# A change to a kernel

A Trainium2 kernel in Tile for eight cores. Each change is traced through the code before it is run; then its result is given, and at the end why.

## The reference

~~~python
import math
import jax, jax.numpy as jnp
from jax import lax
import numpy as np
D_MODEL = 1024
BATCH = 1
SEQ = 512
DEPTH = 2
N_MIXERS = 2
N_HEADS = 16
A_LATENT = 128
A_VHEAD = 64
IDX_HEADS = 8
IDX_DIM = 64
TOPK_MAX = 256
Q_BLOCK = 128
B_KV_HEADS = 2
B_HEAD_DIM = 64
WINDOW = 128
D_FF = ((8 * D_MODEL + 3 * 256 - 1) // (3 * 256)) * 256
REL_BUCKETS = 32
REL_MAX_DIST = 128
EPS = 1e-6
A_SIZES = [N_HEADS * A_LATENT, A_LATENT, IDX_HEADS * IDX_DIM, IDX_DIM, IDX_HEADS]
A_IN = sum(A_SIZES)
B_SIZES = [N_HEADS * B_HEAD_DIM, B_KV_HEADS * B_HEAD_DIM, B_KV_HEADS * B_HEAD_DIM]
B_IN = sum(B_SIZES)
N_A_LAYERS = (DEPTH + 1) // 2
N_B_LAYERS = DEPTH // 2
kernel_name = "hybrid_dsa_swa_sink_t5bias_swiglu"
def _split(proj, sizes):
    offs, o = [], 0
    for s in sizes[:-1]:
        o += s
        offs.append(o)
    return jnp.split(proj, offs, axis=-1)
def rms_norm(x, g):
    xf = x.astype(jnp.float32)
    y = xf * lax.rsqrt(jnp.mean(xf * xf, axis=-1, keepdims=True) + EPS)
    return (y * g.astype(jnp.float32)).astype(x.dtype)
def rel_bucket(rel):
    n = jnp.maximum(rel, 0)
    max_exact = REL_BUCKETS // 2
    nf = jnp.maximum(n, max_exact).astype(jnp.float32)
    large = max_exact + (jnp.log(nf / max_exact) / math.log(REL_MAX_DIST / max_exact)
                         * (REL_BUCKETS - max_exact)).astype(jnp.int32)
    large = jnp.minimum(large, REL_BUCKETS - 1)
    return jnp.where(n < max_exact, n, large)
def dsa_mixer(h, w_in, latent_g, w_uv, w_out, rel_bias):
    B, T, _ = h.shape
    H, R = N_HEADS, A_LATENT
    k_sel = min(TOPK_MAX, T // 4)
    nblk = T // Q_BLOCK
    q_lat, c_kv, q_idx, k_idx, w_idx = _split(h @ w_in, A_SIZES)
    q_lat = q_lat.reshape(B, T, H, R)
    q_idx = q_idx.reshape(B, T, IDX_HEADS, IDX_DIM)
    c_kv = rms_norm(c_kv, latent_g)
    w_idx = w_idx * (IDX_HEADS ** -0.5)
    def to_blocks(a):
        return jnp.moveaxis(a.reshape((B, nblk, Q_BLOCK) + a.shape[2:]), 1, 0)
    s_pos = jnp.arange(T)
    def block(args):
        i, qlb, qib, wib = args
        t_pos = i * Q_BLOCK + jnp.arange(Q_BLOCK)
        dots = jnp.einsum('bqjd,bsd->bqjs', qib, k_idx) * (IDX_DIM ** -0.5)
        score = jnp.einsum('bqj,bqjs->bqs', wib, jax.nn.relu(dots)).astype(jnp.float32)
        causal = s_pos[None, :] <= t_pos[:, None]
        score = jnp.where(causal[None], score, -jnp.inf)
        _, idx = lax.top_k(score, k_sel)
        valid = idx <= t_pos[None, :, None]
        kv = jax.vmap(lambda c, ix: c[ix])(c_kv, idx)
        logits = jnp.einsum('bqhr,bqkr->bhqk', qlb, kv).astype(jnp.float32) * (R ** -0.5)
        bias = rel_bias[rel_bucket(t_pos[None, :, None] - idx)]
        logits = logits + jnp.transpose(bias, (0, 3, 1, 2)).astype(jnp.float32)
        logits = jnp.where(valid[:, None], logits, -jnp.inf)
        p = jax.nn.softmax(logits, axis=-1).astype(kv.dtype)
        return jnp.einsum('bhqk,bqkr->bqhr', p, kv)
    o = lax.map(block, (jnp.arange(nblk), to_blocks(q_lat), to_blocks(q_idx), to_blocks(w_idx)))
    o = jnp.moveaxis(o, 0, 1).reshape(B, T, H, R)
    o = jnp.einsum('bthr,hrd->bthd', o, w_uv).reshape(B, T, H * A_VHEAD)
    return o @ w_out
def swa_mixer(h, w_in, b_in, sinks, w_out, b_out, rel_bias):
    B, T, _ = h.shape
    W, G, KV, Dh = WINDOW, N_HEADS // B_KV_HEADS, B_KV_HEADS, B_HEAD_DIM
    nb = T // W
    q, k, v = _split(h @ w_in + b_in, B_SIZES)
    q = q.reshape(B, nb, W, KV, G, Dh)
    k = k.reshape(B, nb, W, KV, Dh)
    v = v.reshape(B, nb, W, KV, Dh)
    def with_prev(a):
        prev = jnp.pad(a, ((0, 0), (1, 0), (0, 0), (0, 0), (0, 0)))[:, :-1]
        return jnp.concatenate([prev, a], axis=2)
    kk, vv = with_prev(k), with_prev(v)
    logits = jnp.einsum('bnqkgd,bnskd->bnkgqs', q, kk).astype(jnp.float32) * (Dh ** -0.5)
    rel = (W + jnp.arange(W))[:, None] - jnp.arange(2 * W)[None, :]
    in_win = (rel >= 0) & (rel < W)
    key_exists = (jnp.arange(nb)[:, None] * W + jnp.arange(2 * W)[None, :] - W) >= 0
    mask = in_win[None] & key_exists[:, None, :]
    bias = rel_bias[rel_bucket(rel)].reshape(W, 2 * W, KV, G)
    logits = logits + jnp.transpose(bias, (2, 3, 0, 1)).astype(jnp.float32)
    logits = jnp.where(mask[None, :, None, None], logits, -jnp.inf)
    sink = jnp.broadcast_to(sinks.reshape(KV, G)[None, None, :, :, None, None].astype(jnp.float32),
                            logits.shape[:-1] + (1,))
    p = jax.nn.softmax(jnp.concatenate([logits, sink], axis=-1), axis=-1)[..., :-1]
    o = jnp.einsum('bnkgqs,bnskd->bnqkgd', p.astype(vv.dtype), vv)
    return o.reshape(B, T, N_HEADS * Dh) @ w_out + b_out
def swiglu(h, w_gate_up, w_down):
    g, u = jnp.split(h @ w_gate_up, 2, axis=-1)
    return (jax.nn.silu(g) * u) @ w_down
def setup_float32(seed: int = 0) -> dict:
    key = jax.random.key(0)
    ks = jax.random.split(key, 20)
    f = jnp.float32
    def w(k, shape, fan_in):
        return jax.random.normal(k, shape, f) * (fan_in ** -0.5)
    def gain(k, shape):
        return 1.0 + 0.02 * jax.random.normal(k, shape, f)
    return {
        "x": jax.random.normal(ks[0], (BATCH, SEQ, D_MODEL), f),
        "rel_bias": 0.5 * jax.random.normal(ks[1], (REL_BUCKETS, N_HEADS), f),
        "attn_norm": gain(ks[2], (DEPTH, D_MODEL)),
        "ffn_norm": gain(ks[3], (DEPTH, D_MODEL)),
        "final_norm": gain(ks[4], (D_MODEL,)),
        "a_w_in": w(ks[5], (N_A_LAYERS, D_MODEL, A_IN), D_MODEL),
        "a_latent_norm": gain(ks[6], (N_A_LAYERS, A_LATENT)),
        "a_w_uv": w(ks[7], (N_A_LAYERS, N_HEADS, A_LATENT, A_VHEAD), A_LATENT),
        "a_w_out": w(ks[8], (N_A_LAYERS, N_HEADS * A_VHEAD, D_MODEL), N_HEADS * A_VHEAD),
        "b_w_in": w(ks[9], (N_B_LAYERS, D_MODEL, B_IN), D_MODEL),
        "b_b_in": 0.02 * jax.random.normal(ks[10], (N_B_LAYERS, B_IN), f),
        "b_sinks": 0.5 * jax.random.normal(ks[11], (N_B_LAYERS, N_HEADS), f),
        "b_w_out": w(ks[12], (N_B_LAYERS, N_HEADS * B_HEAD_DIM, D_MODEL), N_HEADS * B_HEAD_DIM),
        "b_b_out": 0.02 * jax.random.normal(ks[13], (N_B_LAYERS, D_MODEL), f),
        "ffn_w_gate_up": w(ks[14], (DEPTH, D_MODEL, 2 * D_FF), D_MODEL),
        "ffn_w_down": w(ks[15], (DEPTH, D_FF, D_MODEL), D_FF),
    }
def reference_float32(x, rel_bias, attn_norm, ffn_norm, final_norm,
              a_w_in, a_latent_norm, a_w_uv, a_w_out,
              b_w_in, b_b_in, b_sinks, b_w_out, b_b_out,
              ffn_w_gate_up, ffn_w_down):
    for layer in range(DEPTH):
        j = layer // N_MIXERS
        h = rms_norm(x, attn_norm[layer])
        if layer % N_MIXERS == 0:
            x = x + dsa_mixer(h, a_w_in[j], a_latent_norm[j], a_w_uv[j], a_w_out[j], rel_bias)
        else:
            x = x + swa_mixer(h, b_w_in[j], b_b_in[j], b_sinks[j], b_w_out[j], b_b_out[j], rel_bias)
        h = rms_norm(x, ffn_norm[layer])
        x = x + swiglu(h, ffn_w_gate_up[layer], ffn_w_down[layer])
    return rms_norm(x, final_norm)
_drawn_inputs = setup_float32
def setup_float32(seed=0):
    import zlib
    import numpy as np
    out = dict(_drawn_inputs(seed))
    spreads = {}
    factors = {'ffn_norm': 2.842,
     'final_norm': 8.289,
     'a_latent_norm': 6.796,
     'b_b_in': 21.914,
     'b_sinks': 31.51,
     'b_b_out': 18.451}
    for name, (base, spread) in spreads.items():
        noise = np.random.default_rng([zlib.crc32(name.encode()), seed]).standard_normal(out[name].shape)
        drawn = base * np.exp(spread * noise) if base else spread * noise
        out[name] = __import__('jax').numpy.asarray(drawn.astype(out[name].dtype))
    for name, factor in factors.items():
        out[name] = (out[name] * factor).astype(out[name].dtype)
    return out
def setup_inputs():
    return {k: jnp.asarray(v).astype(jnp.bfloat16) for k, v in setup_float32(0).items()}
def reference(**inputs):
    out = reference_float32(**{k: v.astype(jnp.float32) for k, v in inputs.items()})
    return jax.tree.map(lambda v: v.astype(jnp.bfloat16), out)
~~~

## The kernel

This version passes the check below. Parts that the changes do not touch are left out, as marked.

~~~python
import ml_dtypes
import numpy as np
import concourse.bass as bass
from concourse import mybir
G8 = [list(range(8))]
BF = mybir.dt.bfloat16
F32 = mybir.dt.float32
AF = mybir.ActivationFunctionType
ALU = mybir.AluOpType
AX = mybir.AxisListType
NEG = -1e30
DFF_C = 352
EPS = 1e-6
# ... lines 14 to 61 left out
class Plan:
    LAT = 0.16
    def __init__(self, slots):
        self.eng = {}
# ... lines 66 to 70 left out
    def add(self, gen, at=0.0, prio=None, first=None):
        self.run_list.append([gen, first, at, prio or (lambda: (0, 0))])
    def _start(self, rq):
# ... lines 74 to 80 left out
        ready = t
# ... lines 82 to 87 left out
        for e in rq["eng"]:
            t = max(t, self.eng.get(e, 0.0))
        rq["pick"] = None
        if rq["alt"]:
            rq["pick"] = min((max(t, self.eng.get(e, 0.0)) + d + rq["bias"].get(e, 0.0), e) for e, d in rq["alt"].items())[1]
            t = max(t, self.eng.get(rq["pick"], 0.0))
        return t, ready
    def _step(self, item, token):
        try:
            item[1] = item[0].send(token)
            item[1]["at"] = item[2]
        except StopIteration:
            self.run_list.remove(item)
    def go(self):
        for it in list(self.run_list):
            if it[1] is None:
                self._step(it, None)
            else:
                it[1]["at"] = it[2]
        while self.run_list:
            cands = []
            for it in self.run_list:
                s = self._start(it[1])
# ... lines 111 to 117 stand in the diff
                rq["eng"] = {rq["pick"]: rq["alt"][rq["pick"]]}
# ... lines 119 to 124 stand in the diff
                end = max(t + 0.55, self.eng.get("dma", 0.0)) + rq["dma"]
                self.eng["dma"] = end
                end += 0.3
            for tag in rq["alloc"]:
                s = self.slots[tag]
                k = min((v, k) for k, v in enumerate(s) if v is not None)[1]
                s[k] = None
                rq["held"].append((tag, k))
            for h in rq["free"]:
                for tag, k in h:
                    self.slots[tag][k] = end + self.LAT
            token = end + self.LAT
            if rq["sets"]:
                self.done[rq["sets"]] = token
            self._step(it, token)
def rq(eng, deps=(), alloc=(), held=None, free=(), sets=None, dma=0.0, alt=None, bias=None):
    return dict(eng=eng, deps=deps, alloc=list(alloc), held=[] if held is None else held, free=free, sets=sets, dma=dma, alt=alt, bias=bias or {})
def mm(n, cols=128):
    return n * max(0.035, 0.066 * cols / 128)
def act(cols):
    return (cols + 130) / 1200.0
def dve(cols):
    return (cols + 65) / 960.0
def kernel(tc, ins, outs):
    nc = tc.nc
    ins = {k: v[:] for k, v in ins.items()}
# ... lines 151 to 158 left out
    with tc.sbuf_pool(name="w", bufs=1) as wp, tc.sbuf_pool(name="s", bufs=1) as sp, \
            tc.psum_pool(name="pbig", bufs=1) as pbig, tc.psum_pool(name="pfl", bufs=1) as pfl, tc.manual_schedule():
        def big(slot, shape, dt=F32):
            if isinstance(slot, tuple):
                slot = slot[1]
            return pbig.tile(shape, dt, name=f"big{slot}", tag=f"b{slot}")
# ... lines 165 to 190 left out
        nc.gpsimd.dma_start(out=vec[:], in_=ins["attn_norm"].rearrange("l (k p) -> (l k) p", p=128))
        nc.gpsimd.dma_start(out=rbx[0:32, :], in_=ins["rel_bias"])
# ... lines 193 to 199 left out
        load_qi(nc.sync, 3)
        nc.gpsimd.dma_start(out=self_[:], in_=d_sel[:])
        nc.gpsimd.dma_start(out=latg[:], in_=ins["a_latent_norm"].to_broadcast([64, 128]))
        ident = eyes[:, 0:128]
        anti = eyes[:, 128:256]
# ... lines 205 to 211 stand in the diff
        w_uv = wp.tile([128, 2, 64], BF, name="w_uv")
        w_ao = wp.tile([128, 8, 128], BF, name="w_ao")
        w_bq = wp.tile([128, 8, 128], BF, name="w_bq")
        w_bkv = wp.tile([128, 8, 128], BF, name="w_bkv")
        sinkb = sp.tile([128, 2], BF, name="sinkb")
        w_bo = wp.tile([128, 8, 128], BF, name="w_bo")
        w_gu = [wp.tile([128, 8, 2, 384], BF, name=f"w_gu{l}") for l in range(2)]
        w_dn = [wp.tile([128, 3, 8, 128], BF, name=f"w_dn{l}") for l in range(2)]
        bwin = ins["b_w_in"][0].rearrange("(k p) f -> p k f", p=128)
        kx = sp.tile([128, 8, 64], F32, name="kx")
        kvx = sp.tile([128, 4, 128], BF, name="kvx")
        kvtx = sp.tile([128, 8, 64], BF, name="kvtx")
        hx0 = sp.tile([128, 8, 8, 16], BF, name="hx0")
        hx1 = sp.tile([128, 8, 8, 48], BF, name="hx1")
        mx1 = sp.tile([128, 8, 64], BF, name="mx1")
        mx2 = sp.tile([128, 8, 128], BF, name="mx2")
# ... lines 228 to 237 stand in the diff
                s = cc.sems[slot[0]]
                slot[0] += 1
                inc = cc.remote_dma_broadcast_einops(dst, src, remote_sem=s, **kw)
                cc.wait_inc(s, inc, acquire=[dst if acq is None else acq])
            qbd = fp.tile([128, 3, 2, 4, 16], F32, name="qbd")
            nc.vector.memset(qbd[:], 0.0)
            selw = fp.tile([128, 3, 240], F32, name="selw")
            nc.vector.memset(selw[:], 0.0)
            nc.gpsimd.memset(vec2[:], 0.0)
            own = bass.ds(pid * 128, 128)
# ... lines 248 to 253 stand in the diff
                nc.gpsimd.memset(w_gu[l][:, :, :, 352:384], 0.0)
            keep_warm(7)
            gps = big(2, [128, 16], BF)
            nc.tensor.transpose(gps[:], vec[:], ident[0:16, 0:16])
            gA = sp.tile([128, 16], F32, name="gA")
            nc.vector.tensor_copy(gA[:], gps[:])
            xps = [big(i, [128, 4, 64], BF) for i in range(2)]
            for k in range(8):
                nc.tensor.transpose(xps[k // 4][:, k % 4, :], xrow[:, 128 * k:128 * k + 128], ident[0:64, 0:64])
# ... lines 263 to 268 left out
            for i in range(2):
                nc.scalar.activation(sq0[:, hv[i]], xps[i][:], AF.Square)
                nc.vector.tensor_tensor(out=xg0[:, hv[i]], in0=xps[i][:], in1=gA[:, hv[i]].unsqueeze(2).to_broadcast([128, 4, 64]), op=ALU.mult)
            rs0 = fp.tile([128, 64], F32, name="rs0")
            for i in range(2):
                nc.scalar.copy(hh[:, hv[i]], xg0[:, hv[i]])
                nc.vector.tensor_tensor(out=hl[:, hv[i]], in0=xg0[:, hv[i]], in1=hh[:, hv[i]], op=ALU.subtract)
            sm0 = big(2, [128, 512])
# ... lines 277 to 286 stand in the diff
                for k in range(8):
                    nc.tensor.matmul(kps[:], lhsT=w_ki[:, k, :], rhs=h[:, k, :], start=(k == 0 and i == 0), stop=(k == 7 and i == 1))
            ki = fp.tile([128, 64], F32, name="ki")
            wT = fp.tile([8, 48], F32, name="wT")
            nc.vector.tensor_tensor(out=ki[0:64, :], in0=kps[0:64, :], in1=rs0[0:64, :], op=ALU.mult)
            gki = nc.vector.tensor_tensor(out=ki[64:128, :], in0=kps[0:64, :], in1=rs0[0:64, :], op=ALU.mult)
            send(kx[:], ki[:], repeat="R p f -> S p R f")
            h0 = fp.tile([128, 8, 64], BF, name="h0")
            gh0 = nc.vector.tensor_tensor(out=h0[:], in0=xg0[:], in1=rs0[:].unsqueeze(1).to_broadcast([128, 8, 64]), op=ALU.mult)
            h0a = fp.tile([128, 8, 16], BF, name="h0a")
            h0b = fp.tile([128, 8, 48], BF, name="h0b")
            nc.gpsimd.tensor_tensor(out=h0a[:], in0=xg0[:, :, 0:16], in1=rs0[:, 0:16].unsqueeze(1).to_broadcast([128, 8, 16]), op=ALU.mult)
            send(hx0[:], h0a[:], repeat="R p k t -> S p R k t")
            nc.scalar.copy(wT[:], kps[64:72, 16:64])
            def after(dma, g):
                tc.add_manual_dep(dma.ins, g.ins.name, mybir.DependencyInfo(mybir.DependencyClass.Sync, mybir.DependencyReason.DATA), reason="order the loads")
            after(nc.sync.dma_start(out=w_q[:], in_=win[:, :, bass.ds(pid * 256, 256)]), gki)
            qps = [big(4, [128, 48])[:], big(2, [128, 48])[:], big(5, [128, 48])[:], big(6, [128, 48])[:]]
            for c in range(4):
                for i, h in enumerate((hh, hl)):
# ... lines 307 to 339 left out
            cps = big(4, [64, 128])
# ... lines 341 to 362 left out
            def topk(key, sc, w, dst):
# ... lines 364 to 387 left out
                for i, d in enumerate((64, 32, 16, 8, 4, 2, 1)):
                    a, b = (mg[(i + e) % 2][:].rearrange("p (x two d) -> p two x d", two=2, d=d) for e in (0, 1))
                    t0 = t
                    for o, op in enumerate((ALU.max, ALU.min)):
                        t = yield rq({"DVE": 0.136}, [t0])
                        nc.vector.tensor_tensor(out=b[:, o], in0=a[:, 0], in1=a[:, 1], op=op)
                t = yield rq({"DVE": 0.2}, [t])
                q2 = sp.tile([32, 128], F32, name=f"q2{key}")
                nc.vector.tensor_copy(q2[:], mg[1][32:64, ::-1])
                t = yield rq({"DVE": 0.2}, [t])
                nc.vector.tensor_tensor(out=q2[:], in0=mg[1][0:32, :], in1=q2[:], op=ALU.max)
                t = yield rq({"DVE": 0.2}, [t])
                th = sp.tile([128, 1], F32, name=f"thr{key}")
                nc.vector.tensor_reduce(out=th[0:32, :], in_=q2[:], axis=AX.X, op=ALU.min)
                t = yield rq({"DVE": 0.14}, [t])
                nc.vector.tensor_copy(th[32:64, :], th[0:32, :])
                nc.vector.tensor_copy(th[64:128, :], th[0:64, :])
                t = yield rq({"DVE": (w / 2 + 66) / 960.0}, [t])
                msk = sp.tile([128, w], BF, name=f"msk{key}")
                nc.vector.tensor_scalar(out=msk[:], in0=sc[:], scalar1=th[:, 0:1], scalar2=NEG, op0=ALU.is_lt, op1=ALU.mult)
                t = yield rq({"Pool": 0.1}, [t], dma=0.2 * w / 32, sets=f"mask{key}")
                send(dst[:], msk[:], repeat="R (x t) f -> S (R t) x f", sizes={"x": 8, "t": 16})
            tk1 = topk(1, sc1, 64, mx1)
            tk2 = topk(2, sc2, 128, mx2)
# ... lines 412 to 422 stand in the diff
            sps1 = big(0, [128, 64])
            headsum(sps1, (0,), {0: 0})
            nc.vector.tensor_tensor(out=sc1[:], in0=sps1[:], in1=cm1[:], op=ALU.add)
            tk1_rq = tk1.send(0.0)
            kvps = big(3, [128, 64], BF)
            nc.tensor.transpose(kvps[:], kv[:], ident[0:64, 0:64])
            kvt = fp.tile([128, 64], BF, name="kvt")
            gkv = nc.scalar.copy(kvt[:], kvps[:])
            send(kvtx[:], kvt[:], repeat="R p f -> S p R f")
            send(kvx[:], kv[:], repeat="R (b t) f -> S (R t) b f", sizes={"b": 4, "t": 16})
            dots(5, 2, 256, 256, 1)
            dots(6, 1, 0, 384, 1)
            qp0 = big(4, [128, 2, 128])
            for h in range(2):
                for k in range(8):
                    nc.tensor.matmul(qp0[:, h, :].rearrange("p (r t) -> p r t", r=8), lhsT=w_q[:, k, 128 * h:128 * h + 128], rhs=hx0[:, :, k, :], start=(k == 0), stop=(k == 7))
            qT0 = sp.tile([128, 2, 128], BF, name="qT0")
            nc.scalar.mul(qT0[:], qp0[:], 128.0 ** -0.5)
            sps2 = big(2, [128, 128])
            headsum(sps2, (2, 1), {1: 0, 2: 1})
            for _ in range(14):
                tk1_rq = tk1.send(0.0)
            nc.gpsimd.tensor_tensor(out=h0b[:], in0=xg0[:, :, 16:64], in1=rs0[:, 16:64].unsqueeze(1).to_broadcast([128, 8, 48]), op=ALU.mult)
            send(hx1[:], h0b[:], repeat="R p k t -> S p R k t")
            kvT = sp.tile([128, 512], BF, name="kvT")
            kvT_v, kvtx_v = kvT[:].rearrange("p (b r t) -> p b r t", r=8, t=16), kvtx[:].rearrange("p r (b t) -> p b r t", b=4)
            nc.gpsimd.tensor_copy(kvT_v[:, 0:1], kvtx_v[:, 0:1])
# ... lines 450 to 455 stand in the diff
            rp = rpool.__enter__()
            rpool3 = tc.sbuf_pool(name="r3", bufs=3, reuse_waits="tile")
            rp3 = rpool3.__enter__()
            qB, kB, vB = {}, {}, {}
# ... lines 460 to 462 left out
            nc.vector.tensor_tensor(out=sc2[:], in0=sps2[:], in1=cm2[:], op=ALU.add)
            P = Plan({"big": 7})
# ... lines 465 to 472 left out
            def gated(out, in_, after=None):
                dma = nc.sync.dma_start(out=out, in_=in_)
# ... lines 475 to 480 left out
                tc.add_manual_dep(dma.ins, g.ins.name, mybir.DependencyInfo(mybir.DependencyClass.Sync, mybir.DependencyReason.DATA), reason="pace the weight loads")
            def loads():
# ... lines 483 to 496 left out
                parts += [(vec2[5:6, :], ins["b_b_in"][:, bass.ds(pid * 128, 128)]),
                          (vec2[6:7, 0:64], ins["b_b_in"][:, bass.ds(kvh * 64 + 1024, 64)]),
                          (vec2[7:8, 64:128], ins["b_b_in"][:, bass.ds(kvh * 64 + 1152, 64)])]
# ... lines 500 to 503 left out
                parts += [(w_bo[:, c:c + 4], ins["b_w_out"][0].rearrange("(k p) d -> p k d", p=128)[:, c:c + 4]) for c in (0, 4)]
# ... lines 505 to 507 left out
            gB = sp.tile([128, 8], F32, name="gB")
            bqs = sp.tile([128, 1], F32, name="bqs")
            def small_gains():
                for c, at, key in ((5, 2.0, "gN"), (8, 20.0, "gB")):
                    h = []
                    t = yield rq({"PE": 0.1}, [at], alloc=["big"], held=h)
                    ps = big(h[0], [128, 8], BF)
                    nc.tensor.transpose(ps[:, 0:c], vec2[0:c, :], ident[0:c, 0:c])
                    t = yield rq({"DVE": 0.2}, [t], free=[h], sets=key)
                    if c == 5:
                        nc.vector.tensor_copy(gB[:, 0:5], ps[:, 0:5])
                    else:
# ... lines 520 to 526 stand in the diff
                t = yield rq({"Pool": 0.1}, [t], dma=0.73)
                send(ovx[stage][b][:], ov[:], repeat="R p t -> S p R t")
                w = (w_ao, w_bo)[stage]
                h = []
                t = yield rq({"PE": mm(8 + (stage == 0))}, [t], alloc=["big"], held=h)
                ps = big(h[0], [128, 384])
                for c in range(8):
                    nc.tensor.matmul(ps[:, 0:128], lhsT=w[:, c, :], rhs=ovx[stage][b][:, c, :], start=(c == 0), stop=(c == 7 and stage == 1))
# ... lines 535 to 544 stand in the diff
                    r = either(128, [t])
                    t = yield r
                    copy(r, x[:], ps[:, 0:128])
# ... lines 548 to 580 stand in the diff
                if r["pick"] == "ACT":
                    nc.scalar.activation(sq[:], x[:], AF.Square)
                else:
                    nc.vector.tensor_tensor(out=sq[:], in0=x[:], in1=x[:], op=ALU.mult)
                t = yield rq({"PE": mm(1)}, [t])
                nc.tensor.matmul(ps[0:1, 128:256], lhsT=ones[:, 0:1], rhs=sq[:], start=True, stop=True)
                st = rp.tile([1, 128], F32, name="st", tag="st")
# ... lines 588 to 602 stand in the diff
                rc = rp.tile([128, 2], F32, name="rc", tag="rc")
                pr = [rp3.tile([128, 520], BF, name=f"pr{h}", tag=f"pr{h}") for h in range(2)]
                dg = [rp3.tile([128, 128], BF, name=f"dg{h}", tag=f"dg{h}") for h in range(2)]
                pt = [rp3.tile([128, 4, 128], BF, name=f"pt{h}", tag=f"pt{h}") for h in range(2)]
                n = cols.stop - cols.start
                tm, te, td, tt, tv = [0, 0], [0, 0], [0, 0], [0, 0], [0, 0]
                for h in range(2):
                    tm[h] = yield rq({"DVE": dve(n)}, [t[h]])
                    nc.vector.tensor_reduce(out=nm[:, h:h + 1], in_=lg[h][:, cols], axis=AX.X, op=ALU.max, negate=True)
                for h in range(2):
                    te[h] = yield rq({"ACT": act(n) + 0.1}, [tm[h]])
                    nc.scalar.activation(pr[h][:, cols], lg[h][:, cols], AF.Exp, bias=nm[:, h:h + 1], accum_out=sm[:, h:h + 1])
                for h in range(2):
                    td[h] = yield rq({"DVE": 0.08}, [te[h]])
                    nc.vector.reciprocal(rc[:, h:h + 1], sm[:, h:h + 1])
                    r = rq({}, [td[h]], alt={"DVE": 0.17, "ACT": 0.2})
                    td[h] = yield r
                    if r["pick"] == "ACT":
                        nc.scalar.activation(dg[h][:], ident, AF.Copy, scale=rc[:, h:h + 1])
                    else:
                        nc.vector.tensor_scalar(out=dg[h][:], in0=ident, scalar1=rc[:, h:h + 1], scalar2=None, op0=ALU.mult)
# ... lines 624 to 627 left out
                for h in range(2):
                    src = lg[h][:, 0:128 * m].rearrange("p (c t) -> p c t", c=m)
# ... lines 630 to 635 left out
            def attn_a(b):
# ... lines 637 to 667 left out
                for h in range(2):
                    t = yield rq({"PE": mm(nk)}, [tv[h]])
                    for j in range(nk):
                        nc.tensor.matmul(lg[h][:, 0:128], lhsT=kvx[:, j, :], rhs=pt[h][:, j], start=(j == 0), stop=(j == nk - 1))
                    r = either(128, [t])
                    to[h] = yield r
                    copy(r, oT[h][:], lg[h][:, 0:128])
                t = yield rq({"PE": mm(2)}, to)
                for h in range(2):
                    nc.tensor.matmul(lg[0][64 * h:64 * h + 64, 256:384], lhsT=w_uv[:, h, :], rhs=oT[h][:], start=True, stop=True)
                r = either(128, [t], free=[hl_])
                t = yield r
                ov = rp3.tile([128, 128], BF, name="ov", tag="ov")
                copy(r, ov[:], lg[0][:, 256:384])
                return (yield from spread_out(0, b, ov, t))
            def ffn(l, b, t, ts):
                ag = agx[2 * l][b]
                hg = []
                tj = [0, 0]
                for f in range(3):
                    tj[0] = yield rq({"PE": mm(8)}, [t], alloc=["big", "big"] if f == 0 else [], held=hg)
                    if f == 0:
# ... lines 690 to 739 stand in the diff
                hq = []
                tq = yield rq({"PE": mm(8)}, [t, "gB"], alloc=["big", "big"], held=hq)
                qp = big(hq[0], [128, 128])
                kp = big(hq[1], [128, 3, 128])
                def proj(w, out):
                    for k in range(8):
                        nc.tensor.matmul(out, lhsT=w[:, k, :], rhs=ag[:, k, :], start=(k == 0), stop=(k == 7))
# ... lines 747 to 756 stand in the diff
                tk_ = yield rq({"DVE": 0.2}, [tk_, ts])
                ks = rp.tile([128, 128], F32, name="ks", tag="ks")
                nc.vector.tensor_tensor(out=ks[:], in0=kp[:, 0, :], in1=rb[:], op=ALU.mult)
                t1 = yield rq({"ACT": 0.4}, [tq])
                for h in range(2):
                    hp = slice(64 * h, 64 * h + 64)
                    nc.scalar.activation(qB[b][hp, h, :], qs[hp, :], AF.Identity, bias=bqs[hp, 0:1], scale=0.125)
                kB[b] = sp.tile([128, 128], BF, name=f"kB{b}")
                r = rq({}, [tk_], alt={"DVE": 0.13, "Pool": 0.35})
                t3 = yield r
                vt = rp.tile([128, 128], BF, name="vt", tag="vt")
                (nc.vector if r["pick"] == "DVE" else nc.gpsimd).tensor_scalar(out=vt[64:128, :], in0=ks[64:128, :], scalar1=gB[64:128, 7:8], scalar2=None, op0=ALU.add)
                t2 = yield rq({"DVE": 0.27}, [tk_])
                for h in range(2):
                    nc.vector.tensor_scalar(out=kB[b][64 * h:64 * h + 64, :], in0=ks[0:64, :], scalar1=gB[0:64, 6:7], scalar2=None, op0=ALU.add)
                t3 = yield rq({"PE": 0.06}, [t3])
                nc.tensor.matmul(kp[:, 2, 0:64], lhsT=vt[64:128, :], rhs=ident[64:128, 64:128], start=True, stop=True)
                t3 = yield rq({"DVE": 0.15}, [t3], free=[hq], sets=f"kv{b}")
                vB[b] = sp.tile([128, 64], BF, name=f"vB{b}")
                nc.vector.tensor_copy(vB[b][:], kp[:, 2, 0:64])
# ... lines 777 to 781 left out
                for h in range(2):
                    tl[h] = yield rq({"PE": mm(2 * len(kbs)) + 0.03}, [t1, t2] + ([f"kv{b - 1}"] if b else []), alloc=[] if h else ["big", "big"], held=hl_)
                    lg.append(big(hl_[h], [128, 512]))
# ... lines 785 to 788 left out
                    nc.tensor.matmul(lg[h][:, 256:257], lhsT=ident, rhs=sinkb[:, h:h + 1], start=True, stop=True)
                pt, tv = yield from softmax(lg, slice(o0, 257), tl, [128 * (kb - b + 1) for kb in kbs])
                t = yield rq({"PE": mm(2 * len(kbs))}, tv + [t3])
                for h in range(2):
                    for i, kb in enumerate(kbs):
                        nc.tensor.matmul(lg[0][64 * h:64 * h + 64, 384:512], lhsT=vB[kb][:], rhs=pt[h][:, i], start=(i == 0), stop=(i == len(kbs) - 1))
                r = either(128, [t], free=[hl_])
                t = yield r
# ... lines 797 to 818 stand in the diff
                stage[b] = 1
                tt = yield from residual(0, b, *y)
                stage[b] = 2
                y = yield from ffn(0, b, *tt)
                stage[b] = 3
                tt = yield from residual(1, b, *y)
                stage[b] = 4
                y = yield from attn_b(b, *tt)
                stage[b] = 5
                tt = yield from residual(2, b, *y)
# ... lines 829 to 837 stand in the diff
            P.eng["DVE"] = 0.2
            P.add(loads())
            P.add(tk1, prio=lambda: (-2, 0), first=tk1_rq)
            P.add(tk2, prio=lambda: (-1, 0))
            P.add(small_gains())
            for b in range(4):
                P.add(chain(b), prio=rank(b))
# ... lines 845 to 847 left out
~~~

## The check

Each version is built for the chip and then run in the instruction-level simulator with its race detector on. The run must end, and the outputs must be finite and agree with the reference within bounds. A version can fail by a data race, a semaphore race, a deadlock, NaN or inf, wrong values, a read of memory that it has not written, or a refusal by the build. The simulator fills memory that was never written with NaN and refuses most reads of bytes that still belong to an earlier tile. Tile gives a tile its slot at its first write; tiles of one tag take their slots in the order in which the code first writes them, while other ready work may be reordered; a deadlock over slots is found when the kernel is built. The race detector takes semaphore waits and drains, with what follows from them, as order. Queue order serves between TensorE's matmuls and transposes, except in the row-tile case below; on another engine it does not order a compute instruction's write after an earlier compute instruction's read, whatever the distance. It also counts as data races, when nothing orders them, two engines on one PSUM bank and 32-partition quadrant, reads included; two matmuls from different row tiles of one tiling mode into one bank and quadrant; and two Pool instructions in which different Q7 cores both read or both write the same 16 partitions, the cores being counted from each operand's start partition. A wait on an engine's compute instruction covers its earlier compute instructions. Most reads of SBUF or PSUM bytes last written under another tensor's name are refused, padding included.

## Change 1, to the kernel above

~~~diff
--- before.py
+++ after.py
@@ -111,7 +111,7 @@
                 if s is not None:
                     cands.append((s[0], s[1], it))
             lim = min(c[0] for c in cands) + self.slack
-            t, _, it = min((c for c in cands if c[0] <= lim), key=lambda c: (c[2][3](), c[0], c[1]))
+            t, ready, it = min((c for c in cands if c[0] <= lim), key=lambda c: (c[2][3](), c[0], c[1]))
             rq = it[1]
             end = t
             if rq["pick"]:
@@ -119,6 +119,8 @@
             if "PE" in rq["eng"] and self.fill:
                 self.fill(t - self.eng.get("PE", 0.0))
             for e, d in rq["eng"].items():
+                if e == "PE" and ready > self.eng.get("PE", 0.0) - 0.1:
+                    d += 0.11
                 self.eng[e] = t + d
                 end = max(end, t + d)
             if rq["dma"]:
@@ -205,7 +207,7 @@
         perm = eyes[:, 256:384]
         nc.vector.memset(rbx[32:33, :], NEG)
         ones = sp.tile([128, 128], BF, name="ones")
-        nc.vector.memset(ones[:], 1.0)
+        nc.vector.memset(ones[:], 1.0 / 1024)
         epsc = sp.tile([128, 1], F32, name="epsc")
         nc.vector.memset(epsc[:], EPS)
         vec2 = sp.tile([8, 128], BF, name="vec2")
@@ -228,10 +230,10 @@
         ovx = [[sp.tile([128, 8, 128], BF, name=f"ovx{b}") for b in range(4)]] * 2
         acx = [[[sp.tile([128, 8, 128], BF, name=f"acx{b}_{f}") for f in range(3)] for b in range(4)]] * 2
         agx = [[sp.tile([128, 8, 128], BF, name=f"agx{b}") for b in range(4)]] * 3
-        ssx = [[sp.tile([8, 128], F32, name=f"ssx{s}_{b}") for b in range(4)] for s in range(4)]
-        ox = agx[0]
-        outsx = [kx[:], kvx[:], kvtx[:], hx0[:], hx1[:], mx1[:], mx2[:]] + [t[:] for r in ovx[:1] + agx[:1] + ssx for t in r] + [t[:] for r in acx[0] for t in r]
-        NS = 7 + 8 + 24 + 12 + 16 + 4
+        ssx = [[sp.tile([8, 128], F32, name=f"ssx{s}_{b}") for b in range(4)] for s in range(3)]
+        ox = [sp.tile([128, 8, 130], BF, name=f"ox{b}") for b in range(4)]
+        outsx = [kx[:], kvx[:], kvtx[:], hx0[:], hx1[:], mx1[:], mx2[:]] + [t[:] for r in ovx[:1] + agx[:1] + ssx + [ox] for t in r] + [t[:] for r in acx[0] for t in r]
+        NS = 7 + 8 + 24 + 12 + 12 + 4
         with tc.collective(replica_groups=G8, shared_outs=outsx, sems=NS) as cc:
             slot = [0]
             def send(dst, src, acq=None, **kw):
@@ -248,6 +250,8 @@
             nc.gpsimd.dma_start(out=vec2[0:2, :], in_=ins["ffn_norm"][:, own])
             nc.gpsimd.dma_start(out=vec2[2:3, :], in_=ins["attn_norm"][1:2, own])
             nc.gpsimd.dma_start(out=vec2[3:4, :], in_=ins["final_norm"][own].rearrange("(o p) -> o p", o=1))
+            gfin = sp.tile([128, 128], BF, name="gfin")
+            nc.gpsimd.dma_start(out=gfin[:], in_=ins["final_norm"][own].rearrange("(o p) -> o p", o=1).to_broadcast([128, 128]))
             nc.gpsimd.dma_start(out=vec2[4:5, :], in_=ins["b_b_out"][:, own])
             nc.gpsimd.dma_start(out=sinkb[:], in_=ins["b_sinks"].to_broadcast([128, 2]))
             for l in range(2):
@@ -277,10 +281,10 @@
             ss0 = sm0[:, 0:64]
             for k in range(8):
                 nc.tensor.matmul(ss0, lhsT=ones[:], rhs=sq0[:, k, :], start=(k == 0), stop=(k == 7))
-            def rstd(out, ss, d):
-                nc.scalar.activation(out, ss, AF.Ln, scale=1.0 / d, bias=epsc[0:ss.shape[0], 0:1])
+            def rstd(out, mean):
+                nc.scalar.activation(out, mean, AF.Ln, bias=epsc[0:mean.shape[0], 0:1])
                 nc.scalar.activation(out, out, AF.Exp, scale=-0.5)
-            rstd(rs0[:], ss0, 1024)
+            rstd(rs0[:], ss0)
             kps = big(3, [72, 64])
             keep_warm(1)
             for i, h in enumerate((hh, hl)):
@@ -412,11 +416,12 @@
             tk1_rq = tk1.send(None)
             csq = fp.tile([64, 128], F32, name="csq")
             css = fp.tile([64, 1], F32, name="css")
-            nc.scalar.activation(csq[:], cps[:], AF.Square, accum_out=css[:])
+            nc.scalar.activation(csq[:], cps[:], AF.Square, scale=128.0 ** -0.5, accum_out=css[:])
             dots(5, 0, 0, 128, 1)
             dots(6, 0, 128, 128, 0)
             crs = fp.tile([64, 1], F32, name="crs")
-            rstd(crs[:], css[:], 128)
+            rstd(crs[:], css[:])
+            nc.scalar.preload_act_table_set("exp_and_others")
             kv = fp.tile([64, 128], BF, name="kv")
             nc.vector.scalar_tensor_tensor(out=kv[:], in0=cps[:], scalar=crs[:, 0:1], in1=latg[:], op0=ALU.mult, op1=ALU.mult)
             dots(1, 2, 0, 256, 1)
@@ -450,6 +455,10 @@
             nc.gpsimd.tensor_copy(kvT_v[:, 1:4], kvtx_v[:, 1:4])
             ones32 = sp.tile([8, 128], F32, name="ones32")
             nc.gpsimd.memset(ones32[:], 1.0)
+            mhalf = sp.tile([128, 1], F32, name="mhalf")
+            nc.gpsimd.memset(mhalf[:], -0.5)
+            id32 = sp.tile([128, 128], F32, name="id32")
+            nc.gpsimd.tensor_copy(id32[:], ident)
             xT = [None] * 4
             fpool.__exit__(None, None, None)
             rpool = tc.sbuf_pool(name="r", bufs=4, reuse_waits="tile")
@@ -520,7 +529,7 @@
                         nc.vector.tensor_copy(gB[:, 5:8], ps[:, 5:8])
                         nc.vector.tensor_scalar(out=bqs[:], in0=gB[:, 5:6], scalar1=0.125, scalar2=None, op0=ALU.mult)
             def either(n, deps, **kw):
-                return rq({}, deps, alt={"ACT": act(n), "DVE": dve(n)}, **kw)
+                return rq({}, deps, alt={"ACT": act(n), "DVE": dve(n)}, bias={"DVE": 0.0}, **kw)
             def copy(r, out, in_):
                 (nc.scalar.copy if r["pick"] == "ACT" else nc.vector.tensor_copy)(out, in_)
             def spread_out(stage, b, ov, t):
@@ -535,10 +544,6 @@
                 if stage == 0:
                     nc.tensor.matmul(ps[:, 0:128], lhsT=xo[:, b, :], rhs=perm, start=False, stop=True)
                 return ps, h, t
-            def nat(ap):
-                return ap.rearrange("p (t r) -> p r t", r=8)
-            def rot(ap):
-                return ap.rearrange("p (r t) -> p r t", r=8)
             def residual(stage, b, ps, h, t):
                 x = sp.tile([128, 128], F32, name=f"x{stage}_{b}")
                 if stage == 0:
@@ -548,33 +553,20 @@
                 elif stage == 2:
                     t = yield rq({"DVE": 0.2}, [t, "gN"])
                     nc.vector.scalar_tensor_tensor(out=x[:], in0=ps[:, 0:128], scalar=gB[:, 4:5], in1=xT[b][:], op0=ALU.add, op1=ALU.add)
-                elif stage == 1:
+                else:
                     t = yield rq({"DVE": 0.2}, [t])
                     nc.vector.tensor_tensor(out=x[:], in0=ps[:, 0:128], in1=xT[b][:], op=ALU.add)
-                else:
-                    t = yield rq({"DVE": 0.2}, [t])
-                    nc.vector.tensor_tensor(out=nat(x[:]), in0=rot(ps[:, 0:128]), in1=rot(xT[b][:]), op=ALU.add)
                 xT[b] = x
-                g = gB[:, (0, 2, 1, 3)[stage]:(0, 2, 1, 3)[stage] + 1]
+                g = gB[:, (0, 2, 1)[stage]:(0, 2, 1)[stage] + 1]
                 xg = rp.tile([128, 128], BF, name="xg", tag="xg")
-                r = rq({}, [t, "gN"], alt={"ACT": 0.2, "DVE": 0.13, "Pool": 0.35})
+                r = rq({}, [t, "gN"], alt={"ACT": 0.3, "DVE": 0.2, "Pool": 0.38})
                 tx = yield r
                 if r["pick"] == "ACT":
                     nc.scalar.activation(xg[:], x[:], AF.Copy, scale=g)
                 else:
                     (nc.vector if r["pick"] == "DVE" else nc.gpsimd).tensor_scalar(out=xg[:], in0=x[:], scalar1=g, scalar2=None, op0=ALU.mult)
-                if stage < 3:
-                    tx = yield rq({"Pool": 0.1}, [tx], dma=0.73)
-                    send(agx[stage][b][:], xg[:], repeat="R p t -> S p R t")
-                else:
-                    tx = yield rq({"PE": mm(1)}, [tx])
-                    nc.tensor.matmul(ps[:, 256:384], lhsT=xg[:], rhs=ident, start=True, stop=True)
-                    r = either(128, [tx])
-                    tx = yield r
-                    orow = rp.tile([128, 128], BF, name="orow", tag="orow")
-                    copy(r, orow[:], ps[:, 256:384])
-                    tx = yield rq({"Pool": 0.1}, [tx], dma=0.73)
-                    send(ox[b][:], orow[:], repeat="R p f -> S p R f")
+                tx = yield rq({"Pool": 0.1}, [tx], dma=0.73)
+                send(agx[stage][b][:], xg[:], repeat="R p t -> S p R t")
                 sq = rp.tile([128, 128], BF, name="sq", tag="sq")
                 r = rq({}, [t], alt={"ACT": 0.2, "DVE": 0.2})
                 t = yield r
@@ -588,15 +580,24 @@
                 r = either(128, [t], free=[h])
                 t = yield r
                 copy(r, st[:], ps[0:1, 128:256])
-                ts = yield rq({"Pool": 0.1}, [t], dma=0.1)
+                ts = yield rq({"Pool": 0.1}, [t], dma=0.02)
                 send(ssx[stage][b][:], st[:], repeat="R p t -> S (R p) t")
                 return tx, ts
-            def total(stage, b, out):
-                nc.tensor.matmul(out, lhsT=ones32[:], rhs=ssx[stage][b][:], start=True, stop=True)
-            def inv_rms(tot):
+            def inv_rms(stage, b, ps, c, ts):
+                ts = yield rq({"PE": 0.1}, [ts])
+                nc.tensor.matmul(ps[:, c, 0:1], lhsT=ssx[stage][b][:], rhs=ones32[:, 0:1], start=True, stop=True)
+                ts = yield rq({"DVE": 0.08}, [ts])
+                rs = rp.tile([128, 1], F32, name="rs", tag="rs")
+                nc.vector.tensor_scalar(out=rs[:], in0=ps[:, c, 0:1], scalar1=EPS, scalar2=None, op0=ALU.add)
+                ts = yield rq({"Pool": 0.45}, [ts])
+                nc.gpsimd.tensor_tensor(out=rs[:], in0=rs[:], in1=mhalf[:], op=ALU.pow)
+                ts = yield rq({"PE": 0.27}, [ts])
+                nc.tensor.matmul(ps[:, c, :], lhsT=rs[:].to_broadcast([128, 128]), rhs=id32[:], start=True, stop=True)
+                r = either(128, [ts])
+                ts = yield r
                 rb = rp3.tile([128, 128], F32, name="rb", tag="rb")
-                rstd(rb[:], tot, 1024)
-                return rb
+                copy(r, rb[:], ps[:, c, :])
+                return rb, ts
             def softmax(lg, cols, t, cs):
                 nm = rp.tile([128, 2], F32, name="nm", tag="nm")
                 sm = rp.tile([128, 2], F32, name="sm_", tag="sm_")
@@ -690,50 +691,51 @@
                         ps = [big(hg[i], [128, 4, 128]) for i in range(2)]
                     for k in range(8):
                         nc.tensor.matmul(ps[0][:, f, :], lhsT=w_gu[l][:, k, 0, 128 * f:128 * f + 128], rhs=ag[:, k, :], start=(k == 0), stop=(k == 7))
-                ts = yield rq({"PE": 0.27}, [ts])
-                total(2 * l, b, ps[0][:, 3, :])
-                ts = yield rq({"ACT": 2 * act(128)}, [ts])
-                rb = inv_rms(ps[0][:, 3, :])
-                rb3 = rb[:].unsqueeze(1).to_broadcast([128, 3, 128])
+                rb, ts = yield from inv_rms(2 * l, b, ps[0], 3, ts)
                 th = rp3.tile([128, 3, 128], F32, name="th", tag="th")
                 gs = rp3.tile([128, 3, 128], F32, name="gs", tag="gs")
+                ac = rp3.tile([128, 3, 128], BF, name="ac", tag="ac")
+                groups = ((0, 2), (2, 3))
+                tu = [0, 0, 0]
                 for f in range(3):
-                    tj[1] = yield rq({"PE": mm(8)}, [])
+                    tu[f] = yield rq({"PE": mm(8)}, [])
                     for k in range(8):
                         nc.tensor.matmul(ps[1][:, f, :], lhsT=w_gu[l][:, k, 1, 128 * f:128 * f + 128], rhs=ag[:, k, :], start=(k == 0), stop=(k == 7))
-                    if f == 0:
-                        tg = yield rq({"DVE": dve(384)}, [tj[0], ts])
-                        nc.vector.tensor_tensor(out=gs[:], in0=ps[0][:, 0:3], in1=rb3, op=ALU.mult)
-                    elif f == 1:
-                        t1 = yield rq({"ACT": act(384)}, [tg])
-                        nc.scalar.activation(th[:], gs[:], AF.Exp, scale=-1.0)
-                t1 = yield rq({"DVE": 0.28}, [t1])
-                nc.vector.tensor_scalar(out=th[:], in0=th[:], scalar1=1e18, scalar2=None, op0=ALU.min)
-                t1 = yield rq({"ACT": 2 * act(384)}, [t1])
-                nc.scalar.activation(th[:], th[:], AF.Ln, bias=1.0)
-                nc.scalar.activation(th[:], th[:], AF.Exp, scale=-1.0)
-                tu = yield rq({"DVE": dve(384)}, [tj[1], ts], free=[hg])
-                us = rp3.tile([128, 3, 128], F32, name="us", tag="us")
-                nc.vector.tensor_tensor(out=us[:], in0=ps[1][:, 0:3], in1=rb3, op=ALU.mult)
-                r = rq({}, [tg, tu], alt={"DVE": dve(384), "Pool": 0.85})
-                tu = yield r
-                (nc.vector if r["pick"] == "DVE" else nc.gpsimd).tensor_tensor(out=us[:], in0=us[:], in1=gs[:], op=ALU.mult)
-                r = rq({}, [t1, tu], alt={"DVE": dve(384), "Pool": 0.85})
-                t = yield r
-                ac = rp3.tile([128, 3, 128], BF, name="ac", tag="ac")
-                (nc.vector if r["pick"] == "DVE" else nc.gpsimd).tensor_tensor(out=ac[:], in0=th[:], in1=us[:], op=ALU.mult)
+                    if f < len(groups):
+                        i, j = groups[f]
+                        n = 128 * (j - i)
+                        rbj = rb[:].unsqueeze(1).to_broadcast([128, j - i, 128])
+                        t1 = yield rq({"DVE": dve(n)}, [tj[0], ts])
+                        nc.vector.scalar_tensor_tensor(out=gs[:, i:j], in0=ps[0][:, i:j], scalar=0.5, in1=rbj, op0=ALU.mult, op1=ALU.mult)
+                        t2 = yield rq({"ACT": act(n)}, [t1])
+                        nc.scalar.activation(th[:, i:j], gs[:, i:j], AF.Tanh)
+                        r = rq({}, [t1], alt={"DVE": dve(n), "Pool": 0.15 + 0.0022 * n})
+                        t1 = yield r
+                        (nc.vector if r["pick"] == "DVE" else nc.gpsimd).tensor_tensor(out=gs[:, i:j], in0=gs[:, i:j], in1=rbj, op=ALU.mult)
+                        t2 = yield rq({"DVE": dve(n)}, [t1, t2], sets=f"sl{l}{b}{f}")
+                        nc.vector.scalar_tensor_tensor(out=gs[:, i:j], in0=th[:, i:j], scalar=1.0, in1=gs[:, i:j], op0=ALU.add, op1=ALU.mult)
                 tf = [0, 0, 0]
-                for f in range(3):
-                    tf[f] = yield rq({"Pool": 0.1}, [t], dma=0.73)
-                    send(acx[l][b][f][:], ac[:, f, :], repeat="R p t -> S p R t")
+                for g, (i, j) in enumerate(groups):
+                    t = yield rq({"DVE": dve(128 * (j - i))}, [f"sl{l}{b}{g}", tu[j - 1]], free=[hg] if j == 3 else [])
+                    nc.vector.tensor_tensor(out=ac[:, i:j], in0=ps[1][:, i:j], in1=gs[:, i:j], op=ALU.mult)
+                    for f in range(i, j):
+                        q = 128 if f < 2 else 96
+                        tf[f] = yield rq({"Pool": 0.1}, [t], dma=0.73 * q / 128)
+                        send(acx[l][b][f][0:q], ac[0:q, f, :], repeat="R p t -> S p R t")
                 h = []
                 for f in range(3):
                     q = 128 if f < 2 else 96
-                    t = yield rq({"PE": mm(8)}, [tf[f]], alloc=[] if f else ["big"], held=h)
+                    t = yield rq({"PE": mm(8) + (0.27 if l and f == 0 else 0)}, [tf[f]], alloc=[] if f else ["big"], held=h)
                     if f == 0:
                         y = big(h[0], [128, 384])
+                        if l:
+                            nc.tensor.matmul(y[:, 0:128], lhsT=xT[b][:], rhs=id32[:], start=True, stop=False)
                     for c in range(8):
-                        nc.tensor.matmul(y[:, 0:128], lhsT=w_dn[l][0:q, f, c, :], rhs=acx[l][b][f][0:q, c, :], start=(f == 0 and c == 0), stop=(f == 2 and c == 7))
+                        at, end = f == 0 and c == 0, f == 2 and c == 7
+                        if l:
+                            nc.tensor.matmul(y[:, 0:128], lhsT=acx[l][b][f][0:q, c, :], rhs=w_dn[l][0:q, f, c, :], start=False, stop=end)
+                        else:
+                            nc.tensor.matmul(y[:, 0:128], lhsT=w_dn[l][0:q, f, c, :], rhs=acx[l][b][f][0:q, c, :], start=at, stop=end)
                 return y, h, t
             def attn_b(b, t, ts):
                 ag = agx[1][b]
@@ -747,10 +749,7 @@
                 proj(w_bq, qp[:])
                 tk_ = yield rq({"PE": mm(8)}, [])
                 proj(w_bkv, kp[:, 0, :])
-                ts = yield rq({"PE": 0.27}, [ts])
-                total(1, b, kp[:, 1, :])
-                ts = yield rq({"ACT": 2 * act(128)}, [ts])
-                rb = inv_rms(kp[:, 1, :])
+                rb, ts = yield from inv_rms(1, b, kp, 1, ts)
                 tq = yield rq({"DVE": 0.2}, [tq, ts])
                 qs = rp.tile([128, 128], F32, name="qs", tag="qs")
                 nc.vector.tensor_tensor(out=qs[:], in0=qp[:], in1=rb[:], op=ALU.mult)
@@ -797,22 +796,32 @@
                 ov = rp3.tile([128, 128], BF, name="ov", tag="ov")
                 copy(r, ov[:], lg[0][:, 384:512])
                 return (yield from spread_out(1, b, ov, t))
-            def final(b, t, ts):
-                h = []
-                ts = yield rq({"PE": 0.1}, [ts], alloc=["big"], held=h)
-                ps = big(h[0], [128, 8])
-                nc.tensor.matmul(ps[:, 0:1], lhsT=ssx[3][b][:], rhs=ones32[:, 0:1], start=True, stop=True)
-                ts = yield rq({"ACT": 0.2}, [ts], free=[h])
+            def final(b, ps, h, t):
+                orow = rp.tile([128, 130], BF, name="orow", tag="orow")
+                sq = rp.tile([128, 128], BF, name="sq", tag="sq")
+                ms = rp.tile([128, 1], F32, name="ms", tag="ms")
+                t1 = yield rq({"ACT": 0.3}, [t])
+                nc.scalar.activation(sq[:], ps[:, 0:128], AF.Square, scale=1.0 / 32, accum_out=ms[:])
+                t2 = yield rq({"DVE": 0.2}, [t], free=[h])
+                nc.vector.tensor_tensor(out=orow[:, 0:128], in0=ps[:, 0:128], in1=gfin[:], op=ALU.mult)
+                t1 = yield rq({"DVE": 0.14}, [t1])
+                nc.vector.tensor_copy(orow[:, 128:129], ms[:])
+                nc.vector.tensor_tensor(out=orow[:, 129:130], in0=ms[:], in1=orow[:, 128:129], op=ALU.subtract)
+                t = yield rq({"Pool": 0.1}, [t1, t2], dma=0.74)
+                send(ox[b][:], orow[:], repeat="R p f -> S p R f")
+                t = yield rq({"DVE": 0.25}, [t])
                 rs = rp.tile([128, 1], F32, name="rs", tag="rs")
-                rstd(rs[:], ps[:, 0:1], 1024)
-                ob = rp3.tile([128, 1024], BF, name="ob", tag="ob")
-                src = ox[b][:].rearrange("p r f -> p (r f)")
-                t1 = yield rq({"ACT": act(448)}, [t, ts])
-                nc.scalar.activation(ob[:, 0:448], src[:, 0:448], AF.Copy, scale=rs[:, 0:1])
-                t2 = yield rq({"DVE": dve(576) / 2 + 0.05}, [t, ts])
-                nc.vector.tensor_scalar(out=ob[:, 448:1024], in0=src[:, 448:1024], scalar1=rs[:, 0:1], scalar2=None, op0=ALU.mult)
+                nc.vector.tensor_reduce(out=rs[:], in_=ox[b][:, :, 128:130], axis=AX.XY, op=ALU.add)
+                t = yield rq({"Pool": 0.5}, [t])
+                nc.gpsimd.tensor_scalar(out=rs[:], in0=rs[:], scalar1=EPS, scalar2=None, op0=ALU.add)
+                nc.gpsimd.tensor_tensor(out=rs[:], in0=rs[:], in1=mhalf[:], op=ALU.pow)
+                ob = rp3.tile([128, 8, 128], BF, name="ob", tag="ob")
+                t1 = yield rq({"ACT": act(384)}, [t])
+                nc.scalar.activation(ob[:, 0:3], ox[b][:, 0:3, 0:128], AF.Copy, scale=rs[:, 0:1])
+                t2 = yield rq({"DVE": dve(640) / 2 + 0.05}, [t])
+                nc.vector.tensor_scalar(out=ob[:, 3:8], in0=ox[b][:, 3:8, 0:128], scalar1=rs[:, 0:1], scalar2=None, op0=ALU.mult)
                 yield rq({"SP": 0.1}, [t1, t2])
-                nc.sync.dma_start(out=outs[0][0, 128 * b:128 * b + 128, :], in_=ob[:])
+                nc.sync.dma_start(out=outs[0][0, 128 * b:128 * b + 128, :].rearrange("(t r) d -> r t d", r=8), in_=ob[:].rearrange("p r f -> p (r f)"))
             stage = [0] * 4
             def chain(b):
                 y = yield from attn_a(b)
@@ -829,9 +838,7 @@
                 stage[b] = 6
                 y = yield from ffn(1, b, *tt)
                 stage[b] = 7
-                tt = yield from residual(3, b, *y)
-                stage[b] = 8
-                yield from final(b, *tt)
+                yield from final(b, *y)
             def rank(b):
                 return lambda: (stage[b] // 2, b)
             P.done["hank"] = 0.0
~~~

### Trace

Step 1. Hunks in order.
- Plan: `go` keeps `ready` and charges PE 0.11 more when late.
- `ones` becomes 1/1024.
- `ssx` has three stages; `ox` becomes its own [128, 8, 130] tiles; `NS` changes.
- `gfin` is loaded.
- `rstd` drops its divisor; `css` is scaled; an ACT table preload is added.
- `mhalf` and `id32` are added on Pool.
- `either` gets a zero bias.
- `nat`, `rot` and residual stage 3 go.
- `inv_rms` is now a generator: PE, DVE, Pool, PE, copy.
- `ffn`: SiLU by Tanh, groups (0,2) and (2,3), sends of `0:q`; layer 1 makes y token-major and adds x on PE.
- `attn_b` uses the new `inv_rms`.
- `final` takes PSUM directly.
- `chain` drops stage 8.

Step 2. Plan. `cands.append((s[0], s[1], it))` holds three items, so the unpacking fits. `ready > self.eng.get("PE", 0.0) - 0.1` is evaluated before `self.eng[e] = t + d`. Only estimates move; they change issue order, taken up in step 10.

Step 3. Does the scale of `ones` agree at each printed user? `ss0` sums sq0/1024, a mean, and `rstd(rs0[:], ss0)` adds EPS. In `residual`, lhsT=ones[:,0:1] yields the core's share of the mean. `ones32` stays 1.0, so adding eight shares gives the mean. For css, (c·128^-0.5)² summed over 128 columns is the mean. 1/1024 is a power of two, exact in bf16. Uses in left-out lines cannot be seen.

Step 4. Semaphores: one per send. kx, hx0, kvtx, kvx, hx1, mx1, mx2 make 7; ovx 2·4 = 8; acx 2·4·3 = 24; agx 3·4 = 12; ssx 3·4 = 12; ox 4. The sum is 67, and `NS` is 7+8+24+12+12+4 = 67. No slot is reused. `outsx` lists ssx + [ox], so each remote destination is shared; agx[:1] and ovx[:1] still cover the aliases.

Step 5. `inv_rms`. First matmul: lhsT [8,128], rhs [8,1], output [128,1] = mean per token, in ps[:, c, 0:1]. In ffn, ps[0] is 4·128·4 = 2048 B, one bank, c = 3; the gate columns 0 to 2 finished with stop before it. `start=True` clears has_written over the bank but not data, as the Trainium skill's PSUM page says, and no gate matmul accumulates later. In attn_b c = 1, kp[:,0,:] is complete and kp[:,2] starts its own group. Then rs = mean + EPS by DVE from PSUM, pow(-0.5) on Pool over SBUF only, as the skill requires of GpSimd. Second matmul: out[m,n] = Σk rs[k]·id32[k,n] = rs[n], which is what `rb` must hold on all partitions. It overwrites column 0 after DVE's read, a tracked dependency. `id32` and `mhalf` are written by Pool before the Plan starts, each under its own name. Whether Pool accepts pow is not stated by the Trainium skill; the operands are equal fp32 [128,1].

Step 6. SiLU. First pass: gs = 0.5·g_raw·rb = g/2. th = tanh(g/2). Pass two: gs = (g/2)·rb. Pass three: (th+1)·gs = silu(g)·rb. ac = u_raw·gs = silu(g)·u. Loop: f=0 handles columns 0:2, f=1 column 2:3, f=2 only the up matmuls. Keys sl{l}{b}0 and 1 are set before they are awaited. Could the in-place `gs` multiply overtake Tanh's read? Both use gs, so Tile records the write after read even though the Plan gives only `[t1]`. ps[0] and ps[1] lie in separate banks, so up matmuls do not meet DVE's gate reads there. All f columns of ac are written before sends: group 0 covers f=0,1; group 1 covers f=2 with q=96.

Step 7. acx rows 96 to 127 of f=2 are never written now. Who reads them? Both down matmuls slice `[0:q]` with q=96, so nobody. Layer 1 rewrites the same acx buffer remotely; could a peer still be reading layer 0? A sender reaches layer 1 only after ssx, agx and ovx data from every core, and those follow each core's layer 0 down matmuls through residual 1. That chain closes it.

Step 8. Layer 1 down projection. First matmul lhsT=xT[b] [d, token], rhs=id32, gives out[token, d] = x, start=True. The rest, lhsT acx [q, token], rhs w_dn [q, d], have start=False, stop at f=2, c=7. For l=0 `at` is true at the first trip. xT[b] is stage 2's fp32 sp tile, so both operands are fp32. Three different f all start at partition 0, hence one row position.

Step 9. `final`. ps partitions are tokens in r·16+t order. Square with scale 1/32 gives Σx²/1024 in ms. ACT and DVE both read one bank: would that collide? It is one tensor, and same-bank pairs of engines within a tensor are serialized by Tile. orow columns 0:128, 128 and 129 are all written before the send. hi and lo halves over eight cores reduce by XY to the mean; rs gets EPS then pow. The two Pool operations and the DVE cover [128,1] from partition 0, with tracked waits. ob columns 0:3 by ACT, 3:8 by DVE: complete. The store: `(t r) d -> r t d` gives row t·8+r for partition r·16+t, inverse of the removed nat/rot. The DRAM side is [8,16,1024] and the SBUF side [128,1024]: equal element counts and the same order, unequal ranks. SBUF partitions come from dim 0, as the SBUF page demands. Whether the builder takes unequal ranks no printed line settles; this remains a doubt.

Step 10. Slots. rb, th and gs (three buffers) live inside the hold of two big slots, `hg` or `hq`; seven slots allow at most three such chains. rs has four buffers and each of four chains holds at most one. orow, sq and ms have four. ac outlives hg only by its sends on Pool, which wait for the ac writes and earlier Pool work. ob has three buffers for four blocks: the fourth ACT write needs one of the three earlier stores, whose ACT and DVE producers would have to come earlier; the rank by b favours this, but the unseen slack decides it exactly. Pool now waits for remote ssx inside pow, but each core issues the matching send earlier in the same program order, so no ring forms.

Step 11. Legality and space. gfin comes from a [1,128] view broadcast to [128,128]. The broadcast stationary operand is a free-dim step of 0, with partitions from dim 0. Tanh stands in exp_and_others with Exp, and Ln has no printed user after crs. Growth: ox 8320, id32 512, gfin 256, against ssx -2048 and us -4608, a small net; the total cannot be formed.

Step 12. Weighing. No value, order or count was found wrong. Remaining doubts are builder acceptance of the store's ranks and Pool's pow, and ob slots under the new order. The riskiest new access is the in-place gs beside Tanh, closed by Tile's tracking of gs. Forecast: the version should pass.

Verdict before the run: it passes the check (chance of passing: 73 in 100).

### Result

The version passed the check.

## Why change 1 passed

A near version produced NaN or inf:

~~~text
concourse.bass_interp.WorkerFailure: Worker process crashed during simulation: 2 (exit code 1), 4 (exit code 1), 5 (exit code 1)
Worker 2 raised bass_rust.NonfiniteError: orow_2014 has 1 nan elements, 0.006009615384615385%
(The other workers' errors are in this exception's `raised`, and on stderr.)
~~~

From that version to this one:

~~~diff
--- before.py
+++ after.py
@@ -800,13 +800,17 @@
                 orow = rp.tile([128, 130], BF, name="orow", tag="orow")
                 sq = rp.tile([128, 128], BF, name="sq", tag="sq")
+                ms = rp.tile([128, 1], F32, name="ms", tag="ms")
                 t1 = yield rq({"ACT": 0.3}, [t])
-                nc.scalar.activation(sq[:], ps[:, 0:128], AF.Square, scale=1.0 / 32, accum_out=orow[:, 128:130].bitcast(F32))
+                nc.scalar.activation(sq[:], ps[:, 0:128], AF.Square, scale=1.0 / 32, accum_out=ms[:])
                 t2 = yield rq({"DVE": 0.2}, [t], free=[h])
                 nc.vector.tensor_tensor(out=orow[:, 0:128], in0=ps[:, 0:128], in1=gfin[:], op=ALU.mult)
+                t1 = yield rq({"DVE": 0.14}, [t1])
+                nc.vector.tensor_copy(orow[:, 128:129], ms[:])
+                nc.vector.tensor_tensor(out=orow[:, 129:130], in0=ms[:], in1=orow[:, 128:129], op=ALU.subtract)
                 t = yield rq({"Pool": 0.1}, [t1, t2], dma=0.74)
                 send(ox[b][:], orow[:], repeat="R p f -> S p R f")
                 t = yield rq({"DVE": 0.25}, [t])
                 rs = rp.tile([128, 1], F32, name="rs", tag="rs")
-                nc.vector.tensor_reduce(out=rs[:], in_=ox[b][:, :, 128:130].bitcast(F32).rearrange("p r o -> p (r o)"), axis=AX.X, op=ALU.add)
+                nc.vector.tensor_reduce(out=rs[:], in_=ox[b][:, :, 128:130], axis=AX.XY, op=ALU.add)
                 t = yield rq({"Pool": 0.5}, [t])
                 nc.gpsimd.tensor_scalar(out=rs[:], in0=rs[:], scalar1=EPS, scalar2=None, op0=ALU.add)
~~~

The weakest place is how `final` carries the fp32 square sum inside the bf16 row `orow`. In the near version `accum_out=orow[:, 128:130].bitcast(F32)` laid raw fp32 bits over two bf16 columns. The low half is mantissa bits; read as bf16 it is NaN whenever its eight exponent bits are all ones and its seven low bits are not zero. The message fits: `orow` holds 128·130 = 16640 elements, and 1/16640 is 0.0060096%. So one half-word was a NaN pattern, on values that were finite as fp32. Which column held it is not printed; column 128, likely.

The message shows it: here the simulator judged the contents of `orow` as bf16, the dtype in which the send reads them. The version that passes keeps the fp32 value in `ms` and writes two genuine bf16 numbers, `nc.vector.tensor_copy(orow[:, 128:129], ms[:])` and the remainder by `op=ALU.subtract`. Both are finite whenever `ms` is finite and not so near the top of the fp32 range that it rounds to infinity in bf16. `tensor_reduce` over `ox[b][:, :, 128:130]` with `AX.XY` then adds 8·2 = 16 values into fp32 `rs`, the mean up to the remainder's rounding.

On the chip the near form would likely have been harmless, since the send is a push of bytes and the reader bitcasts back; not run.

The trace in hindsight. One aside in step 9 is false: the store does not invert the removed nat/rot. Those lines also took position r·16+t to t·8+r, so the store makes the same reordering in their place; the row formula in the step is right. Step 9 decided it: it saw "hi and lo halves over eight cores reduce by XY to the mean" and that all 130 columns are written before the send. It did not ask why a split was needed in place of raw fp32 bits, so the risk that the near run shows was passed over unnamed. The recounts hold: 67 semaphores; growth 8320 + 512 + 256 against 2048 + 4608.

The result settles three open doubts: the store of unequal ranks, `ALU.pow` on Pool, and the three `ob` buffers for four blocks, all accepted by build and simulator. Steps 3, 10 and 11 rested partly on left-out lines: other users of `ones`, `slack`, and the space total.

To carry over. When a change packs an fp32 value into a bf16 tile, check whether the halves are finite as bf16: raw bits can form a NaN that this simulator reports, while a rounded value and its remainder are finite for any finite value that does not round to infinity in bf16.
